# A change to a kernel

A Trainium2 kernel in raw Bass. Each change is traced through the code before it is run; then its result is given, and at the end why.

## The inputs

From the reference program:

~~~python
D_MODEL = 1024
BATCH = 1
SEQ = 256
DEPTH = 2
N_MIXERS = 2
N_META = 16
GRID_W = 64
NA_KH = 8
NA_KW = 16
NA_HEADS = 16
NA_HEAD_DIM = D_MODEL // NA_HEADS
DA_HEADS = 8
DA_HEAD_DIM = D_MODEL // (2 * DA_HEADS)
T5_BUCKETS = 32
T5_MAX_DIST = 128
Q_BLOCK = 128
D_FF = int(math.ceil(8 * D_MODEL / 3 / 128)) * 128
FFN_RES = 0.5
RMS_EPS = 1e-6
N_A_LAYERS = (DEPTH + 1) // 2
N_B_LAYERS = DEPTH // 2
DEPTH_2 = 1
CHUNK = 64
RW_HEADS = 8
RW_HEAD_DIM = 64
RW_WIDTH = RW_HEADS * RW_HEAD_DIM
RW_DECAY_LORA = 64
RW_AAA_LORA = 64
RW_GATE_LORA = 128
RW_GN_EPS = 64e-5
ML_HEADS = 4
ML_HEAD_DIM = 128
ML_WIDTH = ML_HEADS * ML_HEAD_DIM
ML_CONV = 4
ML_NORM_EPS = 1e-5
N_BRANCH = 2
PEER_HEADS = 8
PEER_KEYS = 128
PEER_EXPERTS = PEER_KEYS * PEER_KEYS
PEER_QDIM = 256
PEER_HALF = PEER_QDIM // 2
PEER_TOPK = 16
PEER_TOKEN_BLOCK = 128
RW_COLS = 3 * RW_WIDTH + RW_DECAY_LORA + RW_AAA_LORA + RW_GATE_LORA
ML_COLS = 4 * ML_WIDTH + 2 * ML_HEADS
GATE_COLS = N_BRANCH * D_MODEL
def setup_inputs(seed=0):
    out = dict(first_inputs(seed))
    for name, value in second_inputs(seed + 1).items():
        if name != "x":
            out[name + "_2"] = value
    return out
def setup_inputs(seed=0):
    import zlib
    import numpy as np
    out = dict(_drawn_inputs(seed))
    spreads = {}
    factors = {'da_subln_g': 4.03,
     'norm1_g_2': 6.213,
     'rw_a0_2': 6.694,
     'rw_k_k_2': 36.72,
     'rw_k_a_2': 5.085,
     'rw_gn_w_2': 64.0,
     'rw_gn_b_2': 64.0,
     'ml_conv_q_b_2': 200.0,
     'ml_conv_k_b_2': 200.0,
     'ml_b_i_2': 64.0,
     'ml_norm_w_2': 64.0,
     'gate_b_2': 8.0,
     'norm2_g_2': 50.24,
     'final_g_2': 21.571,
     'rw_w0_2': 4.647,
     'rw_w_up_2': 8.0,
     'ml_conv_q_w_2': 8.0,
     'ml_conv_k_w_2': 8.0,
     'ml_b_f_2': 21.501,
     'peer_w_q_2': 3.575,
     'peer_sub_keys_2': 3.46,
     'peer_u_2': 4.238,
     'peer_v_2': 3.545}
    for name, (base, spread) in spreads.items():
        noise = np.random.default_rng([zlib.crc32(name.encode()), seed]).standard_normal(out[name].shape)
        drawn = base * np.exp(spread * noise) if base else spread * noise
        out[name] = __import__('jax').numpy.asarray(drawn.astype(out[name].dtype))
    for name, factor in factors.items():
        out[name] = (out[name] * factor).astype(out[name].dtype)
    return out
~~~

## The kernel

This version passes the check below. Parts that the changes do not touch are left out, as marked.

~~~python
import math
from contextlib import ExitStack
import numpy as np
import concourse.bass as bass
from concourse import mybir
F32 = mybir.dt.float32
F32R = mybir.dt.float32r
U32 = mybir.dt.uint32
ALU = mybir.AluOpType
ACT = mybir.ActivationFunctionType
AX = mybir.AxisListType
P = 128
D = 1024
KD = D // P
SEQ = 256
META = 16
T = SEQ + META
# ... lines 18 to 25 left out
CH = 64
# ... lines 27 to 51 left out
SLOTS = 4
SLOT_COLS = 11 * P
COLUMNS = {}
_at = 0
for _name, _n in [("norm_g", 12 * 8), ("norm1_g", 8), ("norm2_g", 8), ("b_qk", 16), ("b_o", 8), ("mu", 14),
                  ("w0", 4), ("a0", 4), ("k_k", 4), ("k_a", 4), ("r_k", 4), ("cq_w", 16), ("cq_b", 4),
                  ("ck_w", 16), ("ck_b", 4), ("gate_b", 16), ("ml_w", 4), ("gn_w", 4), ("gn_b", 4),
                  ("subln", 1), ("eps", 1)]:
# ... lines 60 to 66 left out
        self.sem = sem
# ... lines 68 to 87 left out
    last, fills, first = [None] * SLOTS, [0] * SLOTS, 0
    for w in stream:
        w.first = first
        w.held = list(last)
        w.fills_before = list(fills)
# ... lines 93 to 117 left out
def program(nc, a, out, dump=None):
    dump = dump or {}
    with ExitStack() as whole:
        def sb_in(ctx, name, shape, dt=F32):
            return ctx.enter_context(nc.sbuf_tensor(name, shape, dt))
# ... lines 123 to 125 left out
        ring = sb_in(whole, "ring", [P, SLOTS, SLOT_COLS])
# ... lines 127 to 129 left out
        ones = sb_in(whole, "ones", [P, P])
        def col(name, i):
            return cols[:, COLUMNS[name][0] + i:COLUMNS[name][0] + i + 1]
        ring_full = [tally(f"ring_full_{s}") for s in range(SLOTS)]
# ... lines 134 to 137 left out
        hi_done, lo_done = tally("hi_done"), tally("lo_done")
# ... lines 139 to 143 left out
        W = {name: Weights(a[name], n) for name, n in marks.items()}
# ... lines 145 to 179 left out
        def pe_linear(pe, w, parts, rhs, kt, ntok, nbuf, bank0=0):
# ... lines 181 to 210 left out
META_BATCHES = [(0, 12), (12, 4)]
def first_block(nc, a, env):
    whole, sb_in, ps, h2, cols, W, col, ident, ones = (
        env[x] for x in ("whole", "sb_in", "ps", "h", "cols", "W", "col", "ident", "ones"))
    ring, ring_full, hi_done, lo_done, loaded = (env[x] for x in ("ring", "ring_full", "hi_done", "lo_done", "loaded"))
    V, A = nc.vector, nc.scalar
    def flags(*names):
        own.extend(nc.alloc_semaphore(name="f_" + n) for n in names)
        return own[-len(names):]
# ... lines 220 to 223 left out
    first = {name: W[name].first for name in stages}
# ... lines 225 to 232 left out
    used, taken = flags("used", "taken")
    (y_squared, y_summed, y_std, y_inv, h_new, x_hi, x_lo, h_squared, h_summed, h_std, h_inv) = flags(
        "y_squared", "y_summed", "y_std", "y_inv", "h_new", "x_hi", "x_lo", "h_squared", "h_summed", "h_std", "h_inv")
    h_raised, h_back, y_gathered, h_gathered, eps_squared = flags("h_raised", "h_back", "y_gathered", "h_gathered", "eps_squared")
    silued, producted, hidden_hi, hidden_lo = flags("silued", "producted", "hidden_hi", "hidden_lo")
    (inv_turned, inv_kept, q_scaled, scored, softened, exped, summed_up, normed, turned, turn_kept, pv_done, o_hi_done, o_lo_done) = flags(
        "inv_turned", "inv_kept", "q_scaled", "scored", "softened", "exped", "summed_up", "normed", "turned", "turn_kept", "pv_done",
        "o_hi_done", "o_lo_done")
    bias_in = flags("bias_in_0", "bias_in_1", "bias_in_2")
    meta_in, meta_zero, m_scored, m_shifted, m_exped, m_normed, m_turned, m_kept, m_pv, m_hi, m_lo = flags(
# ... lines 243 to 249 stand in the diff
        sb_in(ctx, "y_space", [P, KD, T])
        parts = [sb_in(ctx, "w_hi", [P, SLOTS, SLOT_COLS], F32R)]
        sb_in(ctx, "inv_space", [P, T])
        spare = sb_in(ctx, "spare", [P, (W_IN_PARTS_AT - (nc.sbuf_base - base)) // 4])
        x = [sb_in(ctx, f"x_{part}", [P, KD, T], F32R) for part in ("hi", "lo")]
# ... lines 255 to 257 left out
        sq = sb_in(ctx, "sq", [P, KD, T])
# ... lines 259 to 281 left out
        for part in ("hi", "lo"):
# ... lines 283 to 287 left out
        gated, silu, upped, product = (spots[name] for name in ("gated", "silu", "upped", "product"))
# ... lines 289 to 305 left out
            return t.rearrange("p (b t) -> p b t", t=P + META)[:, :, 0:P]
# ... lines 307 to 312 stand in the diff
        def ahead_of(b):
            return 3 if b in (1, 4) else 2
        def sp_program(sp):
            def item(n):
                if n >= SLOTS:
                    sp.wait_ge(lo_done.sem, n - SLOTS + 1)
                sp.dma_start(ring[:, n % SLOTS, 0:width[n]], source[n]).then_inc(ring_full[n % SLOTS].sem, 16)
            def bias_of(i, m):
                if m >= 3:
                    sp.wait_ge(softened, UNITS * i + 2 * m - 4)
                elif m == 0:
                    sp.wait_ge(used, first[("na_v", "da_v")[i]])
                nk = (176 * 2, T)[i]
                sp.dma_start(bias[:, m % 3, :, 0:nk], a[("na_bias", "da_bias")[i]][m]).then_inc(bias_in[m % 3], 16)
# ... lines 327 to 337 stand in the diff
                for i, kind in enumerate(("na", "da")):
                    ahead = n - qk_items[i]
                    if ahead == 0 and i == 0:
                        sp.wait_ge(used, first["na_v"])
# ... lines 342 to 349 left out
        def pe_program(pe):
            def products(slot, t, k, bank, ntok, rhs, start, stop):
                for n, (left, right) in enumerate(TERMS):
                    mm = nc.tensor.matmul(ps[:, bank, 0:ntok], parts[left][:, slot, t * P:(t + 1) * P], rhs[right][:, k, 0:ntok],
                                          start=start and n == 0, stop=stop and n == 2)
                return mm
# ... lines 356 to 366 left out
            def h_sum(b, k):
                pe.wait_ge(h_squared, KD * b + k + 1)
                mm = sum_of(7, sq[:, k, 0:stream(b)[1]], k == 0 and b == 0, k == KD - 1)
                if k == KD - 1:
                    mm.then_inc(h_summed, 1)
# ... lines 372 to 388 left out
            def side_by_side(n0, banks, k, ntok, rhs):
                for n, bank in enumerate(banks):
                    if k == 0:
                        pe.wait_ge(lo_done.sem, n0 + n + 1)
                    mm = products((n0 + n) % SLOTS, k, k, bank, ntok, rhs, k == 0, k == KD - 1)
                    if k == KD - 1:
                        mm.then_inc(used, 1)
            def ffn(n, b):
# ... lines 397 to 404 stand in the diff
                            pe.wait_ge(lo_done.sem, n0 + m + 1)
# ... lines 406 to 421 stand in the diff
                    whole_item(n0 + i, i % 6, ntok, x)
                    if i == 3 and b:
                        h_sum_gathered(b)
                n0, taken0 = first[f"down_{n}"], taken_before[f"down_{n}"]
# ... lines 426 to 439 left out
            def attention(i, b):
# ... lines 441 to 487 left out
                def scores(u):
# ... lines 489 to 656 left out
        def act_program(act):
            def split_hi(n):
                if n >= n_items:
                    ahead = n - n_items
                    act.wait_ge(ring_full[ahead].sem, 16 * (W["w_in"].fills_before[ahead] + 1))
                    act.wait_ge(used, first["down_3"])
                    A.activation(w_in_parts[0][:, ahead, :], ring[:, ahead, 0:D], ACT.Copy).then_inc(hi_done.sem, 1)
                    return
                act.wait_ge(ring_full[n % SLOTS].sem, 16 * (n // SLOTS + 1))
                if n >= SLOTS:
                    act.wait_ge(used, n - SLOTS + 1)
                A.activation(parts[0][:, n % SLOTS, 0:width[n]], ring[:, n % SLOTS, 0:width[n]], ACT.Copy).then_inc(hi_done.sem, 1)
# ... lines 669 to 675 left out
            def boundary(b, n_next):
                stem, ntok = stream(b)
# ... lines 678 to 684 left out
                if b in RAISED:
                    act.wait_ge(y_std, b)
                    if b == 5:
                        A.activation(to_rows(inv_h[:, 0:SEQ]), by_columns(std[:, 0:SEQ]), ACT.Square, scale=math.sqrt(EPS * D / P)).then_inc(eps_squared, 1)
                    else:
                        A.activation(inv_h[:, 0:T], std[:, 0:T], ACT.Square, scale=math.sqrt(EPS * D / P)).then_inc(eps_squared, 1)
                for k in range(KD):
                    if b:
                        act.wait_ge(h_new, KD * (b - 1) + k + 1)
# ... lines 694 to 704 stand in the diff
                act.wait_ge(h_summed, b + 1)
                if b:
                    A.activation(inv_h[:, 0:ntok], ps[:, 7, 0:ntok], ACT.Sqrt, scale=1.0 / D).then_inc(h_std, 1)
                else:
                    A.activation(inv_h[:, 0:ntok], ps[:, 7, 0:ntok], ACT.Sqrt, scale=1.0 / D, bias=eps).then_inc(h_std, 1)
# ... lines 710 to 739 left out
            def attention(i, b):
# ... lines 741 to 795 left out
                def meta_hi(batch):
                    h0, nh = META_BATCHES[batch]
# ... lines 798 to 843 left out
                n0 = first[f"{kind}_o"]
                for m in range(KD):
                    act.wait_ge(used, n0 + m + 1)
                    y_square(b + 1, m, (0, 1, 7, 2, 3, 4, 5, 0)[m], col("b_o", m) if local else None)
# ... lines 848 to 853 stand in the diff
            attention(0, 1)
# ... lines 855 to 858 left out
        def dve_program(dve):
            link = Chain(dve, Tally(v_link))
            def split_lo(n):
                if n >= n_items:
                    ahead = n - n_items
                    dve.wait_ge(hi_done.sem, n + 1)
                    dve.wait_ge(h_new, KD * 5)
                    V.tensor_tensor(w_in_parts[1][:, ahead, :], ring[:, ahead, 0:D], w_in_parts[0][:, ahead, :].bitcast(F32),
                                    ALU.subtract).then_inc(lo_done.sem, 1)
                    return
                dve.wait_ge(hi_done.sem, n + 1)
                V.tensor_tensor(parts[1][:, n % SLOTS, 0:width[n]], ring[:, n % SLOTS, 0:width[n]],
                                parts[0][:, n % SLOTS, 0:width[n]].bitcast(F32), ALU.subtract).then_inc(lo_done.sem, 1)
# ... lines 872 to 876 left out
            def lower(b, k):
                stem, ntok = stream(b)
# ... lines 879 to 901 left out
            def boundary(b, n_next):
                stem, ntok = stream(b)
# ... lines 904 to 924 left out
                def new_x(k):
                    dve.wait_ge(x_hi, KD * b + k + 1)
                    V.scalar_tensor_tensor(out=x[1][:, k, 0:ntok], in0=stem[:, k, 0:ntok], scalar=col(g_in(b)[0], g_in(b)[1] + k),
                                           in1=x[0][:, k, 0:ntok].bitcast(F32), op0=ALU.mult, op1=ALU.subtract).then_inc(x_lo, 1)
                if b:
                    new_h(0)
# ... lines 931 to 943 stand in the diff
                elif b:
                    gather_h_at_once(b)
                for n in range(n_next + 1, n_next + 1 + ahead_of(b)):
                    split_lo(n)
# ... lines 948 to 995 left out
            def attention(i, b):
# ... lines 997 to 1009 left out
                turned_at = 6 if local else 5
                for item in range(3, 8 if local else 6):
# ... lines 1012 to 1023 stand in the diff
                if local:
                    V.memset(meta_t[:, :], 0.0).then_inc(meta_zero, 1)
                else:
                    lam_rows = rows[:, ROWS_A["lambda"][0]:ROWS_A["lambda"][0] + 256].rearrange("p (a b c) -> p a b c", a=2, b=2)
                    link(V.tensor_tensor(sq[:, 0, 0:128].rearrange("p (a c) -> p a c", a=2), lam_rows[:, :, 0, :], lam_rows[:, :, 1, :], ALU.mult))
                    link(V.tensor_reduce(lam[:, 0:2], sq[:, 0, 0:128].rearrange("p (a c) -> p a c", a=2), AX.X, ALU.add))
# ... lines 1030 to 1085 left out
                def meta_shift(batch):
                    h0, nh = META_BATCHES[batch]
# ... lines 1088 to 1133 left out
                if not local:
# ... lines 1135 to 1145 left out
                    def scale_heads(quarter):
                        two = slice(2 * quarter, 2 * quarter + 2)
                        for tile in range(2):
                            part = o_tok[:, tile, 256 * quarter:256 * quarter + 256].rearrange("p (m c) -> p m c", c=P)
# ... lines 1150 to 1179 left out
                n0 = first[f"{kind}_o"]
                for m in range(KD):
                    take_y(b + 1, m, (0, 1, 7, 2, 3, 4, 5, 0)[m], 1.0, col("b_o", m) if local else None)
                    gather_y(b + 1, m)
# ... lines 1184 to 1189 stand in the diff
            ffn(1, 2)
            ffn(2, 3)
# ... lines 1192 to 1217 left out
def second_block(nc, a, out, env):
    h, stored = env["h"], env["stored"]
    dump = env["dump"]
    def save(name, src):
        if name in dump:
# ... lines 1223 to 1226 left out
                    sp.wait_ge(stored.sem, stored.at(16))
# ... lines 1228 to 1235 stand in the diff
N_SPLIT = 3
W_IN_PARTS_AT = 32 * 1024 + 64
# ... lines 1238 to 1262 stand in the diff
    V, A = nc.vector, nc.scalar
    w = W["w_in"]
    DV = P + 1
    AFTER, NOT_BEFORE, LEVEL, LEVEL_T, EYE = 0, 1, 2, 8, 9
    H4 = [P, 4, SEQ]
    def flags(*names):
        return [whole.enter_context(nc.semaphore("x_" + n)) for n in names]
    used, taken, x_hi, x_lo, squared, summed, rooted, inv_done, consts_in, link_v, link_a, zeroed = flags(
# ... lines 1271 to 1274 left out
    gates = sb_in(keep, "gates", [P, 16, SEQ])
    y_rw_at = nc.sbuf_base
    y_rw = [sb_in(keep, f"y_rw_{part}", H4, F32R) for part in ("hi", "lo")]
    y_ml_at = nc.sbuf_base
    y_ml = [sb_in(keep, f"y_ml_{part}", H4, F32R) for part in ("hi", "lo")]
    with ExitStack() as c:
# ... lines 1281 to 1319 left out
        state_new, state, rhs, sa = (sb_in(c, n, [P, 256]) for n in ("state_new", "state", "rw_rhs", "rw_sa"))
# ... lines 1321 to 1324 left out
        small = sb_in(c, "ml_small", [P, 16, 16])
# ... lines 1326 to 1331 stand in the diff
        k_bar, r, v = zs[:, 2:6, :], zs[:, 6:10, :], zs[:, 10:14, :]
# ... lines 1333 to 1337 left out
        mix = over("ml_mix", [P, 8, DV], ld_at)
        level_l = over("level_l", [P, NCH, 256], ldinv_at)
        ml_tok_k = over("ml_tok_k", [P, 8, P], a_at)
        so = over("ml_so", H4, kk_at)
# ... lines 1342 to 1346 left out
        scores, scores_t = over("ml_scores", [P, 8, CH], ldinv_at), over("ml_scores_t", [P, 8, CH], ldinv_at + 8 * CH * 4)
# ... lines 1348 to 1358 left out
        before, until = ld[:, :, :, 0:CH], ld[:, :, :, 1:CH + 1]
# ... lines 1360 to 1387 left out
        def pe_program(pe):
            def products(n, k, bank):
                for j, (left, right) in enumerate(TERMS):
                    mm = nc.tensor.matmul(ps[:, bank, 0:SEQ], parts[left][:, n % N_SPLIT, k * P:(k + 1) * P], x[right][:, k, :],
                                          start=(k == 0 and j == 0), stop=(k == KD - 1 and j == 2))
                return mm
            def x_sum(k):
                pe.wait_ge(squared, k + 1)
                mm = nc.tensor.matmul(ps[:, 7, 0:SEQ], ones[:, :], sq[:, k, :], start=(k == 0), stop=(k == KD - 1))
                if k == KD - 1:
                    mm.then_inc(summed, 1)
            def tile(slot):
                pe.wait_ge(lo_done.sem, w.first + slot + 1)
# ... lines 1401 to 1406 stand in the diff
                pe.wait_ge(consts_in, 16 * 9)
# ... lines 1408 to 1430 left out
            def turn(n):
# ... lines 1432 to 1614 left out
            def phase(name):
                what, *n = name.split()
                n = [int(t) for t in n]
                if what == "lora":
                    lora()
                elif what == "kk_sum":
                    kk_sum()
                elif what == "kk":
                    kk_wide()
                elif what == "turn":
                    turn(*n)
                elif what == "bonus":
                    bonus()
                elif what == "prod":
                    prod(*n)
                elif what == "inv":
                    inv_step(*n)
                elif what == "rec":
                    rec(*n)
                elif what == "gn_back":
                    gn_back()
                elif what == "if_in":
                    if_in()
                elif what == "if_cum":
                    if_cum()
                elif what == "if_wide":
                    if_wide()
                elif what == "v_turn":
                    ml_turn(ml_v, (s["shift_done"], 1), s["v_turned"])
                elif what == "k_turn":
                    ml_turn(ml_k, (s["v_kept"], 2), s["k_turned"])
                elif what == "scores":
                    qk()
                elif what == "s_turn":
                    s_turn()
                elif what == "state":
                    local(*n)
                elif what == "mix":
                    mix_in(*n)
                elif what == "ln_back":
                    ln_back()
# ... lines 1656 to 1675 left out
        def act_program(act):
            link = Chain(act, Tally(link_a))
            def split_hi(n):
                if n >= w.n:
                    return
                act.wait_ge(ring_full[n % SLOTS].sem, 16 * (w.fills_before[n % SLOTS] + n // SLOTS + 1))
                if n >= N_SPLIT:
                    act.wait_ge(used, n - N_SPLIT + 1)
                A.activation(parts[0][:, n % N_SPLIT, :], ring[:, n % SLOTS, 0:D], ACT.Copy).then_inc(hi_done.sem, 1)
# ... lines 1685 to 1729 left out
            def turn(n):
# ... lines 1731 to 1743 left out
            def rec(ch, hop):
# ... lines 1745 to 1747 left out
            def gn_mean():
                act.wait_ge(s["gn_centred"], 1)
                A.activation(t1[:, :, :], y[:, :, :], ACT.Square).then_inc(s["gn_squared"], 1)
            def gn_var():
                act.wait_ge(s["gn_var"], 1)
                A.activation(rw_small[:, 1, :], rw_small[:, 1, :], ACT.Sqrt).then_inc(s["gn_root"], 1)
            def gn_back():
# ... lines 1755 to 1758 left out
            def rw_out():
# ... lines 1760 to 1762 left out
            def silu():
# ... lines 1764 to 1766 left out
            def if_in():
# ... lines 1768 to 1771 left out
            def if_exp():
# ... lines 1773 to 1778 left out
            def v_turn():
                for n in range(2):
                    act.wait_ge(s["v_turned"], n + 1)
                    A.activation(ml_tok_v[:, 4 * n:4 * n + 4, 0:P], ps[:, 6 + n, :].rearrange("p (g v) -> p g v", g=4), ACT.Copy).then_inc(s["v_kept"], 1)
            def k_turn():
                for n in range(2):
                    act.wait_ge(s["k_turned"], n + 1)
                    A.activation(ml_tok_k[:, 4 * n:4 * n + 4, :].rearrange("p g v -> p (g v)"), ps[:, 6 + n, :], ACT.Copy, scale=float(P) ** -0.5).then_inc(s["k_kept"], 1)
# ... lines 1787 to 1795 stand in the diff
                act.wait_ge(s["ln_var"], 1)
                A.activation(tmp, tmp, ACT.Sqrt).then_inc(s["ln_root"], 1)
            def ml_out():
                for two in range(2):
                    act.wait_ge(s["ml_out"], two + 1)
                    A.activation(y_ml[0][:, 2 * two:2 * two + 2, :], so[:, 2 * two:2 * two + 2, :], ACT.Copy).then_inc(s["ml_hi"], 1)
# ... lines 1802 to 1808 left out
            def phase(name):
# ... lines 1810 to 1841 left out
                elif what == "if_exp":
                    if_exp()
                elif what == "v_turn":
                    v_turn()
                elif what == "k_turn":
# ... lines 1847 to 1852 stand in the diff
                    ln_var()
                elif what == "ml_out":
                    ml_out()
                elif what == "gates":
                    gate_sigmoid(*n)
            for k in range(KD):
                act.wait_ge(h_new, k + 1)
                A.activation(x[0][:, k, :], h[:, k, :], ACT.Copy, scale=col("norm1_g", k)).then_inc(x_hi, 1)
                A.activation(sq[:, k, :], h[:, k, :], ACT.Square).then_inc(squared, 1)
            split_hi(3)
# ... lines 1863 to 1869 stand in the diff
                    phase(name)
        def tile_mu(slot):
            return W_IN_ORDER[slot]
        def dve_program(dve):
            link = Chain(dve, Tally(link_v))
            def split_lo(n):
                if n >= w.n:
                    return
                dve.wait_ge(hi_done.sem, w.first + n + 1)
                V.tensor_tensor(parts[1][:, n % N_SPLIT, :], ring[:, n % SLOTS, 0:D], parts[0][:, n % N_SPLIT, :].bitcast(F32),
                                ALU.subtract).then_inc(lo_done.sem, 1)
# ... lines 1881 to 1994 left out
            def rec(ch, hop):
# ... lines 1996 to 2010 left out
            def gn_mean():
# ... lines 2012 to 2014 left out
                V.tensor_tensor(flat(y), flat(y), wide(mean), ALU.subtract).then_inc(s["gn_centred"], 1)
            def gn_var():
# ... lines 2017 to 2022 stand in the diff
            def rw_out():
                for two in range(2):
                    part = (slice(None), slice(2 * two, 2 * two + 2), slice(None))
# ... lines 2026 to 2031 stand in the diff
                    V.tensor_tensor(y_rw[1][part], yn[part], y_rw[0][part].bitcast(F32), ALU.subtract)
            def if_in():
# ... lines 2034 to 2037 left out
            def if_cum():
                dve.wait_ge(s["soft"], 1)
                V.scalar_tensor_tensor(out=c2(lf), in0=f_pre, scalar=0.0, in1=c2(tmp), op0=ALU.min, op1=ALU.subtract).then_inc(s["lf_ready"], 1)
            def if_wide():
# ... lines 2042 to 2046 left out
            def if_max():
# ... lines 2048 to 2059 left out
            def if_exp():
# ... lines 2061 to 2076 left out
            def k_weigh():
# ... lines 2078 to 2100 left out
            def ln_mean():
                dve.wait_ge(s["den_abs"], 1)
                link(V.tensor_tensor(den, den, floor, ALU.max))
                link(V.reciprocal(inv_den, den))
                link(V.tensor_tensor(ml_y[:, :, :], mix[:, :, 0:P], over_v(inv_den), ALU.mult))
                link(V.tensor_reduce(inv_den, ml_y[:, :, :], AX.X, ALU.add))
                link(V.tensor_scalar(inv_den, inv_den, 1.0 / P, None, ALU.mult))
                V.tensor_tensor(ml_y[:, :, :], ml_y[:, :, :], over_v(inv_den), ALU.subtract).then_inc(s["ln_centred"], 1)
            def ln_var():
# ... lines 2110 to 2115 stand in the diff
            def ml_out():
                dve.wait_ge(s["ln_back"], 1)
                dve.wait_ge(s["so_done"], 1)
                for hd in range(MH):
                    m, e = divmod(hd, 2)
                    done = V.scalar_tensor_tensor(out=so[:, hd, :], in0=ps[:, 6 + e, 256 * m:256 * m + 256], scalar=col("ml_w", hd), in1=so[:, hd, :],
# ... lines 2122 to 2127 stand in the diff
                    V.tensor_tensor(y_ml[1][part], so[part], y_ml[0][part].bitcast(F32), ALU.subtract)
            def constants():
# ... lines 2130 to 2137 left out
            def phase(name):
# ... lines 2139 to 2163 left out
                    inv_step(*n)
                elif what == "rec":
# ... lines 2166 to 2171 stand in the diff
                    rw_out()
                elif what == "if_in":
                    if_in()
                elif what == "if_cum":
                    if_cum()
# ... lines 2177 to 2212 left out
            split_lo(3)
            dve.wait_ge(rooted, 1)
# ... lines 2215 to 2227 stand in the diff
                sp_program(sp)
# ... lines 2229 to 2233 left out
                act_program(act)
# ... lines 2235 to 2250 stand in the diff
        "used", "gated", "merged_sum", "merged_hi", "merged_lo", "h_new", "x_hi", "x_lo", "squared", "summed", "rooted", "inv_done",
        "q_taken", "tok_ready", "tok_hi")
    with ExitStack() as c:
        tok = [inputs["tok_hi"], inputs["tok_lo"]]
        iota_k, q, keys = (inputs[n] for n in ("iota_k", "queries", "sub_keys"))
# ... lines 2256 to 2262 stand in the diff
        normed = sb_in(c, "normed", [P, KD, SEQ])
        std, inv = sb_in(c, "std_q", [P, SEQ]), sb_in(c, "inv_q", [P, SEQ])
# ... lines 2265 to 2269 left out
        def pe_program(pe):
# ... lines 2271 to 2294 left out
            def h_sum(n):
                pe.wait_ge(squared, n + 1)
                mm = nc.tensor.matmul(ps[:, 4, 0:SEQ], ones[:, :], sq[:, NEW_H[n], :], start=(n == 0), stop=(n == KD - 1))
                if n == KD - 1:
                    mm.then_inc(summed, 1)
# ... lines 2300 to 2329 left out
        def act_program(act):
            def split_hi(n):
                if n >= w.n:
                    return
                act.wait_ge(ring_full[n % SLOTS].sem, 16 * (w.fills_before[n % SLOTS] + n // SLOTS + 1))
                if n >= NB:
                    act.wait_ge(used, n - NB + 1)
                A.activation(parts[0][:, n % NB, :], ring[:, n % SLOTS, 0:D], ACT.Copy).then_inc(hi_done.sem, 1)
            def high_part(n):
                k = NEW_H[n]
                act.wait_ge(h_new, n + 1)
                A.activation(x[0][:, k, :], h[:, k, :], ACT.Copy, scale=col("norm2_g", k)).then_inc(x_hi, 1)
                A.activation(sq[:, k, :], h[:, k, :], ACT.Square).then_inc(squared, 1)
# ... lines 2343 to 2350 stand in the diff
                if kind == "P":
                    act.wait_ge(merged_sum, m + 1)
                    A.activation(merged[0][:, m, :], total[:, m % 2, :], ACT.Copy).then_inc(merged_hi, 1)
# ... lines 2354 to 2364 left out
        def dve_program(dve):
            def split_lo(n):
                if n >= w.n:
                    return
                dve.wait_ge(hi_done.sem, w.first + n + 1)
                V.tensor_tensor(parts[1][:, n % NB, :], ring[:, n % SLOTS, 0:D], parts[0][:, n % NB, :].bitcast(F32), ALU.subtract).then_inc(lo_done.sem, 1)
            def merge(m):
# ... lines 2372 to 2374 left out
                for side in range(2):
                    last = V.tensor_tensor(branch[:, m % 2, side, :], ps[:, m % 2, 256 * side:256 * side + 256], gates[:, 8 * side + m, :], ALU.mult)
# ... lines 2377 to 2384 left out
            def low_part(n):
                k = NEW_H[n]
# ... lines 2387 to 2394 stand in the diff
                dve.wait_ge(used, item + 1)
# ... lines 2396 to 2442 left out
def peer(nc, a, out, env, save, inputs, past_inputs):
    sb_in, tally, ps, h, ring, W, ident, ones = (env[x] for x in ("sb_in", "tally", "ps", "h", "ring", "W", "ident", "ones"))
    loaded, stored, v_step, mm_done, evac = (env[x] for x in ("loaded", "stored", "v_step", "mm_done", "evac"))
    ring_full, load_stage = (env[x] for x in ("ring_full", "load_stage"))
    lo_done, hi_done = env["lo_done"], env["hi_done"]
    take_hi, take_lo, pe_linear, col = (env[x] for x in ("take_hi", "take_lo", "pe_linear", "col"))
    V, A = nc.vector, nc.scalar
# ... lines 2450 to 2452 left out
    def flags(*names):
        return [tally("peer_" + n) for n in names]
    with ExitStack() as ctx:
# ... lines 2456 to 2499 left out
        with nc.Block() as block:
# ... lines 2501 to 2599 left out
            def _(dve):
# ... lines 2601 to 2605 left out
                for tb in range(2):
# ... lines 2607 to 2624 left out
                    for at, a0, rows, width in PAIR_BLOCKS:
                        shape = [P, PH, rows, width]
                        last = V.tensor_tensor(cand[:, :, at:at + rows * width].rearrange("p h (a b) -> p h a b", b=width),
# ... lines 2628 to 2660 left out
                for tb in range(2):
                    last = V.tensor_tensor(sel[:, tb, 2, :].rearrange("p (h k) -> p h k", h=PH), best[:, tb, :, :],
# ... lines 2663 to 2863 left out
    branches = [weight_tiles(i[name][0]).reshape(KD, P, 4 * P) for name in ("p_rw_2", "p_ml_2")]
# ... lines 2865 to 2902 left out
~~~

## The check

Each version is built for the chip and then run in the instruction-level simulator with its race detector on. The run must end, and the outputs must be finite and agree with the reference within bounds. A version can fail by a data race, a semaphore race, a deadlock, NaN or inf, wrong values, a read of memory that it has not written, or a refusal by the build. The simulator fills memory that was never written with NaN and refuses most reads of bytes that still belong to an earlier tile.

## Change 1, to the kernel above

~~~diff
--- before.py
+++ after.py
@@ -243,7 +243,7 @@
         "meta_in", "meta_zero", "m_scored", "m_shifted", "m_exped", "m_normed", "m_turned", "m_kept", "m_pv", "m_hi", "m_lo")
     h_in = flags("h_in_0", "h_in_1", "h_in_2", "h_in_3")
     small_in, ones_in, rows_in, v_link, lam_in, lam_out = flags("small_in", "ones_in", "rows_in", "v_link", "lam_in", "lam_out")
-    o_taken, sub_squared, sub_std, sub_scaled, o_turned, late_v = flags("o_taken", "sub_squared", "sub_std", "sub_scaled", "o_turned", "late_v")
+    o_taken, sub_squared, sub_std, sub_scaled, o_turned, late_v, warm_in = flags("o_taken", "sub_squared", "sub_std", "sub_scaled", "o_turned", "late_v", "warm_in")
     with ExitStack() as ctx:
         base = nc.sbuf_base
         y, inv_y, w_in_parts = handed_on(nc, base)
@@ -307,6 +307,8 @@
         def unit(u):
             return u // 2, u % 2
         LATE_BANKS = (6, 7, 0)
+        FIRST_SPLITS = {0: 0, 2: 1, 7: 2}
+        FIRST_TILES = ((0, (0, 1, 2)), (1, (0, 1, 2)), (0, (3, 4, 5, 6, 7)), (1, (3, 4, 5, 6, 7)), (2, range(KD)))
         EARLY_HEADS = 6
         def gathered_by(b):
             return sum(KD - 1 if n in (1, 4) else 2 for n in range(1, b + 1))
@@ -327,11 +329,12 @@
             sp.dma_start(cols[:, :], a["cols"]).then_inc(small_in, 16)
             sp.dma_start(h[:, 0:2, 0:T], a["h0"][:, 0:2, :]).then_inc(h_in[0], 16)
             item(0)
-            sp.dma_start(ones[:, :], a["ones"]).then_inc(ones_in, 16)
+            sp.dma_start(h[:, 2:4, 0:T], a["h0"][:, 2:4, :]).then_inc(h_in[1], 16)
             item(1)
-            for n in (1, 2, 3):
+            for n in (2, 3):
                 sp.dma_start(h[:, 2 * n:2 * n + 2, 0:T], a["h0"][:, 2 * n:2 * n + 2, :]).then_inc(h_in[n], 16)
             item(2)
+            sp.dma_start(ones[:, :], a["ones"]).then_inc(ones_in, 16)
             item(3)
             sp.dma_start(ident[:, :], a["ident"]).then_inc(loaded.sem, 16)
             for n in range(SLOTS, n_items):
@@ -397,8 +400,18 @@
                 ntok = tokens_of(n)
                 n0, taken0 = first[f"gate_up_{n}"], taken_before[f"gate_up_{n}"]
                 if b == 0:
+                    for m, ks in FIRST_TILES:
+                        pe.wait_ge(lo_done.sem, m + 1)
+                        for k in ks:
+                            pe.wait_ge(x_hi, k + 1)
+                            pe.wait_ge(x_lo, k + 1)
+                            mm = products(m, k, k, m, ntok, x, k == 0, k == KD - 1)
+                        if ks[-1] == KD - 1:
+                            mm.then_inc(used, 1)
                     pe.wait_ge(ones_in, 16)
-                for k in range(KD):
+                    for k in range(KD):
+                        h_sum(b, k)
+                for k in range(KD if b else 0):
                     pe.wait_ge(x_hi, KD * b + k + 1)
                     for m in range(3):
                         if k == 0:
@@ -406,16 +419,12 @@
                         for left in range(2):
                             nc.tensor.matmul(ps[:, m, 0:ntok], parts[left][:, (n0 + m) % SLOTS, k * P:(k + 1) * P], x[0][:, k, 0:ntok],
                                              start=(k == 0 and left == 0), stop=False)
-                    if k and b == 0:
-                        h_sum(b, k - 1)
                     pe.wait_ge(x_lo, KD * b + k + 1)
                     for m in range(3):
                         mm = nc.tensor.matmul(ps[:, m, 0:ntok], parts[0][:, (n0 + m) % SLOTS, k * P:(k + 1) * P], x[1][:, k, 0:ntok],
                                               start=False, stop=(k == KD - 1))
                         if k == KD - 1:
                             mm.then_inc(used, 1)
-                if b == 0:
-                    h_sum(b, KD - 1)
                 for i in range(3, 2 * KF):
                     if i >= 6:
                         pe.wait_ge(taken, taken0 + i - 5)
@@ -694,11 +703,17 @@
                     elif k % 2 == 0:
                         act.wait_ge(h_in[k // 2], 16)
                     A.activation(x[0][:, k, 0:ntok], stem[:, k, 0:ntok], ACT.Copy, scale=col(g_in(b)[0], g_in(b)[1] + k)).then_inc(x_hi, 1)
-                    if b == 0 and k in (0, 1, 2):
-                        split_hi(k)
+                    if b == 0:
+                        if k in FIRST_SPLITS:
+                            split_hi(FIRST_SPLITS[k])
+                        continue
                     A.activation(sq[:, k, 0:ntok], stem[:, k, 0:ntok], ACT.Square).then_inc(h_squared, 1)
                     if k == 3:
                         split_hi(n_next)
+                if b == 0:
+                    for k in range(KD):
+                        A.activation(sq[:, k, 0:ntok], stem[:, k, 0:ntok], ACT.Square).then_inc(h_squared, 1)
+                    split_hi(n_next)
                 if b:
                     for n in range(n_next + 1, n_next + 1 + ahead_of(b)):
                         split_hi(n)
@@ -848,6 +863,8 @@
                     if m + 1 < KD:
                         split_hi(n0 + m + 4)
                 boundary(b + 1, n0 + KD + 3)
+            act.wait_ge(warm_in, 1)
+            A.activation(spare[:, 1:2], spare[:, 0:1], ACT.Sqrt)
             act.wait_ge(small_in, 16)
             boundary(0, 3)
             ffn(0, 0)
@@ -931,13 +948,13 @@
                     new_h(1)
                 for k in range(KD):
                     new_x(k)
-                    if b == 0 and k in (0, 1, 2):
-                        split_lo(k)
+                    if b == 0 and k in FIRST_SPLITS:
+                        split_lo(FIRST_SPLITS[k])
                     if b and k + 2 < KD:
                         new_h(k + 2)
                     if b in (1, 4) and k:
                         gather_h(b, k - 1)
-                    if k == (KD - 1 if b in (2, 3, 5) else 3):
+                    if k == (KD - 1 if b in (0, 2, 3, 5) else 3):
                         split_lo(n_next)
                 if b in (1, 4):
                     gather_h(b, KD - 1)
@@ -1012,12 +1029,15 @@
                     if item == turned_at:
                         dve.wait_ge(inv_turned, i + 1)
                         V.tensor_copy(inv_tok[:, 0:3], ps[0:96, 6, 0:3]).then_inc(inv_kept, 1)
-                    split_lo(n0 + item + 4)
+                    if local or item < turned_at:
+                        split_lo(n0 + item + 4)
                     if item == turned_at:
                         dve.wait_ge(inv_kept, i + 1)
                         dve.wait_ge(rows_in, 16 * (i + 1))
                         for tile in range(3):
                             take_v(tile, 0)
+                    if not local and item == turned_at:
+                        split_lo(n0 + item + 4)
                 dve.wait_ge(used, n0 + (8 if local else 6))
                 for tile in range(3):
                     take_v(tile, 1)
@@ -1184,6 +1204,7 @@
                     if m + 1 < KD:
                         split_lo(n0 + m + 4)
                 boundary(b + 1, n0 + KD + 3)
+            V.memset(spare[:, 0:1], 1.0).then_inc(warm_in, 1)
             boundary(0, 3)
             ffn(0, 0)
             attention(0, 1)
@@ -1228,8 +1249,8 @@
             stored.advance(16)
     inputs, past_inputs = experts_inputs(nc, nc.sbuf_base)
     with ExitStack() as branches:
-        y_rw, y_ml, gates = mixers(nc, a, env, branches)
-        project(nc, a, env, (y_rw, y_ml), gates, inputs, past_inputs)
+        y_rw, y_ml, gates, project_parts = mixers(nc, a, env, branches, past_inputs)
+        project(nc, a, env, (y_rw, y_ml), gates, inputs, past_inputs, project_parts)
     save("h2", h[:, :, 0:SEQ])
     peer(nc, a, out, env, save, inputs, past_inputs)
 W_IN_ORDER = [12, 13, 4, 5, 6, 7, 0, 1, 2, 3] + list(range(8, 12)) + list(range(14, Z_TILES))
@@ -1238,25 +1259,27 @@
 LAST_INV_AT = KD * T * 4 + SLOTS * SLOT_COLS * 4
 EARLY_ROWS = 5
 PE_AT = {6: ["lora"], 8: ["kk_sum"], 10: ["kk"], 15: ["prod 0", "bonus"], 16: ["prod 1"], 17: ["prod 2"], 18: ["prod 3", "turn 0"],
-         19: ["turn 1"], 20: ["turn 2"], 21: ["if_in"], 23: ["if_cum"], 25: ["if_wide"], 28: ["v_turn"], 29: ["k_turn"], 31: ["scores"],
-         33: ["s_turn"], 34: ["state 0"], 35: ["state 1"], 36: ["state 2"], 37: ["mix 0"], 38: ["mix 1"], 39: ["mix 2"], 40: ["mix 3"],
-         43: ["gn_back", "ln_back"]}
+         19: ["turn 1"], 20: ["turn 2"], 21: ["if_in"], 23: ["if_cum"], 25: ["if_wide"], 28: ["v_turn"], 29: ["k_turn"], 30: ["scores"],
+         31: ["s_turn"], 32: ["state 0"], 33: ["state 1"], 34: ["state 2"], 34.5: ["mix 0"], 35: ["mix 1"], 35.5: ["mix 2"], 36: ["mix 3"],
+         38: ["gn_back"], 40: ["ln_back"]}
 ACT_AT = {3: ["lora_in"], 6: ["kk_sum", "lora"], 8: ["kk_root"], 9: ["decay"], 18: ["turn 0"], 19: ["turn 1"], 20: ["turn 2"], 21: ["if_in"],
-          22: ["silu"], 27: ["if_exp"], 28: ["v_turn"], 29: ["k_turn", "so"], 33: ["s_turn"], 39: ["gates 0 9"], 40: ["gn_mean"],
-          41: ["ln_mean", "gn_var", "ln_var"], 43: ["gn_back"], 44: ["gates 9 14", "rw_out", "ml_out"], 46: ["gates 14 16"]}
+          22: ["silu"], 27: ["if_exp"], 28: ["v_turn"], 29: ["k_turn", "so"], 31: ["s_turn"], 34: ["gn_mean"], 35: ["gn_var"], 36: ["ln_abs"],
+          37: ["ln_mean"], 38: ["ln_var", "gn_back"], 39: ["rw_out"], 40: ["gates 0 10"], 41: ["ml_out"], 44: ["gates 10 14"], 46: ["gates 14 16"]}
 DVE_AT = {4: ["constants"], 7: ["decay"], 8: ["kk_sum"], 9: ["kk_root"], 10: ["kk"], 11: ["hats_a"], 12: ["hats_b"], 13: ["hats_k"], 14: ["hats_r"],
           15: ["prod 0", "bonus"], 16: ["prod 1"], 17: ["prod 2"], 18: ["prod 3"], 21: ["if_in"], 22: ["if_cum"], 23: ["if_wide"],
-          26: ["if_max"], 27: ["if_exp"], 31: ["scores"], 32: ["k_weigh"], 34: ["state 0"], 35: ["state 1"], 36: ["state 2"],
-          37: ["mix 0"], 38: ["mix 1"], 39: ["mix 2"], 40: ["mix 3", "gn_mean"], 41: ["ln_mean", "gn_var", "ln_var"], 43: ["rw_out"], 44: ["ml_out"]}
+          26: ["if_max"], 27: ["if_exp"], 30: ["scores"], 31: ["k_weigh"], 32: ["state 0"], 33: ["state 1"], 34: ["state 2", "gn_mean"],
+          34.5: ["mix 0"], 35: ["mix 1", "gn_var"], 35.5: ["mix 2"], 36: ["mix 3", "gn_done"], 37: ["ln_mean"], 38: ["ln_var"], 39: ["ln_done", "rw_out"],
+          40: ["rw_low"], 41: ["ml_out"], 42: ["ml_low"]}
 for _n in range(11):
     for _at in (PE_AT, ACT_AT, DVE_AT):
         _at.setdefault(18 + _n, []).append(f"inv {_n}")
 for _n in range(12):
     for _at in (PE_AT, ACT_AT, DVE_AT):
-        _at.setdefault(28 + _n, []).insert(0, f"rec {_n // 3} {_n % 3}")
+        _at.setdefault(28 + _n / 2, []).insert(0, f"rec {_n // 3} {_n % 3}")
 N_SLOTS = 47
+PROJECT_AHEAD, NEXT_AT = 4, 43
 AHEAD = 5
-def mixers(nc, a, env, keep):
+def mixers(nc, a, env, keep, past_inputs):
     whole, sb_in, ps, h, cols, W, col, ident, ones = (
         env[x] for x in ("whole", "sb_in", "ps", "h", "cols", "W", "col", "ident", "ones"))
     ring, ring_full, hi_done, lo_done, load_stage = (env[x] for x in ("ring", "ring_full", "hi_done", "lo_done", "load_stage"))
@@ -1326,6 +1349,9 @@
         def over(name, shape, at, dt=F32):
             return nc.alloc_sbuf_tensor_at(name, shape, dt, offset=at)
         y_first, inv_first, parts = env["handed"]
+        w_next = W["project"]
+        next_parts = [nc.alloc_sbuf_tensor_at(f"project_ahead_{part}", [P, PROJECT_AHEAD, D], F32R, offset=past_inputs + n * PROJECT_AHEAD * D * 4)
+                      for n, part in enumerate(("hi", "lo"))]
         sq = over("sq_b", [P, KD, SEQ], base + KD * T * 4)
         lm = over("lm", [P, NCH, 2, 256], y_rw_at)
         ml_state = over("ml_state", [P, 16, DV], y_ml_at)
@@ -1401,6 +1427,9 @@
                 if slot >= AHEAD:
                     pe.wait_ge(taken, max(slot - 1, AHEAD) if slot > AHEAD + 1 else 2)
                 for k in range(KD):
+                    if k == KD // 2:
+                        for name in PE_AT.get(slot - 0.5, ()):
+                            phase(name)
                     mm = products(slot, k, bank_of(slot))
                 mm.then_inc(used, 1)
             def lora():
@@ -1787,9 +1816,10 @@
             def s_turn():
                 act.wait_ge(s["s_turned"], 1)
                 A.activation(scores_t[:, :, :].rearrange("p g t -> p (g t)"), ps[:, 7, :], ACT.Copy).then_inc(s["s_kept"], 1)
-            def ln_mean():
+            def ln_abs():
                 act.wait_ge(s["mixed"], 4)
                 A.activation(den, mix[:, :, P], ACT.Abs).then_inc(s["den_abs"], 1)
+            def ln_mean():
                 act.wait_ge(s["ln_centred"], 1)
                 A.activation(ml_tok_k[:, :, :], ml_y[:, :, :], ACT.Square).then_inc(s["ln_squared"], 1)
             def ln_var():
@@ -1847,6 +1877,8 @@
                     k_turn()
                 elif what == "s_turn":
                     s_turn()
+                elif what == "ln_abs":
+                    ln_abs()
                 elif what == "ln_mean":
                     ln_mean()
                 elif what == "ln_var":
@@ -1863,7 +1895,15 @@
             act.wait_ge(summed, 1)
             A.activation(std[:, :], ps[:, 7, 0:SEQ], ACT.Sqrt, scale=1.0 / D, bias=col("eps", 0)).then_inc(rooted, 1)
             split_hi(4)
+            def next_hi(n):
+                act.wait_ge(ring_full[n % SLOTS].sem, 16 * (w_next.fills_before[n % SLOTS] + 1))
+                act.wait_ge(used, NEXT_AT)
+                A.activation(next_parts[0][:, n, :], ring[:, n % SLOTS, 0:D], ACT.Copy).then_inc(hi_done.sem, 1)
             for slot in range(N_SLOTS):
+                for name in ACT_AT.get(slot - 0.5, ()):
+                    phase(name)
+                if 0 <= slot - NEXT_AT < PROJECT_AHEAD:
+                    next_hi(slot - NEXT_AT)
                 if slot < Z_TILES:
                     tile(slot)
                 for name in ACT_AT.get(slot, ()):
@@ -2017,6 +2057,7 @@
                 dve.wait_ge(s["gn_squared"], 1)
                 link(V.tensor_reduce(var, flat(t1), AX.X, ALU.add))
                 V.tensor_scalar(var, var, 1.0 / CH, GN_EPS, ALU.mult, ALU.add).then_inc(s["gn_var"], 1)
+            def gn_done():
                 dve.wait_ge(s["gn_root"], 1)
                 link(V.reciprocal(mean, var))
                 V.tensor_tensor(flat(y), flat(y), wide(mean), ALU.mult).then_inc(s["gn_done"], 1)
@@ -2026,6 +2067,7 @@
                     dve.wait_ge(s["gn_scaled"], 2 * two + 2)
                     link(V.tensor_tensor(yn[part], yn[part], bv[part], ALU.add))
                     V.tensor_tensor(yn[part], yn[part], g_f[part], ALU.mult).then_inc(s["rw_y"], 1)
+            def rw_low():
                 for two in range(2):
                     part = (slice(None), slice(2 * two, 2 * two + 2), slice(None))
                     dve.wait_ge(s["rw_hi"], two + 1)
@@ -2110,6 +2152,7 @@
                 dve.wait_ge(s["ln_squared"], 1)
                 link(V.tensor_reduce(inv_den, ml_tok_k[:, :, :], AX.X, ALU.add))
                 V.tensor_scalar(tmp, inv_den, 1.0 / P, LN_EPS, ALU.mult, ALU.add).then_inc(s["ln_var"], 1)
+            def ln_done():
                 dve.wait_ge(s["ln_root"], 1)
                 link(V.reciprocal(inv_den, tmp))
                 V.tensor_tensor(ml_y[:, :, :], ml_y[:, :, :], over_v(inv_den), ALU.mult).then_inc(s["ln_done"], 1)
@@ -2122,6 +2165,7 @@
                                                   op0=ALU.mult, op1=ALU.mult)
                     if e:
                         done.then_inc(s["ml_out"], 1)
+            def ml_low():
                 for two in range(2):
                     part = (slice(None), slice(2 * two, 2 * two + 2), slice(None))
                     dve.wait_ge(s["ml_hi"], two + 1)
@@ -2166,6 +2210,14 @@
                     rec(*n)
                 elif what == "gn_mean":
                     gn_mean()
+                elif what == "gn_done":
+                    gn_done()
+                elif what == "rw_low":
+                    rw_low()
+                elif what == "ln_done":
+                    ln_done()
+                elif what == "ml_low":
+                    ml_low()
                 elif what == "gn_var":
                     gn_var()
                 elif what == "rw_out":
@@ -2215,13 +2267,20 @@
             V.reciprocal(inv[:, :], std[:, :]).then_inc(inv_done, 1)
             split_lo(4)
             dve.wait_ge(inv_done, 1)
+            def next_lo(n):
+                dve.wait_ge(hi_done.sem, w_next.first + n + 1)
+                V.tensor_tensor(next_parts[1][:, n, :], ring[:, n % SLOTS, 0:D], next_parts[0][:, n, :].bitcast(F32), ALU.subtract).then_inc(lo_done.sem, 1)
             for slot in range(N_SLOTS):
+                for name in DVE_AT.get(slot - 0.5, ()):
+                    phase(name)
                 if slot < Z_TILES:
                     tile(slot)
                 for name in DVE_AT.get(slot, ()):
                     phase(name)
                 if slot >= 2:
                     split_lo(slot + N_SPLIT)
+                if 0 <= slot - NEXT_AT < PROJECT_AHEAD:
+                    next_lo(slot - NEXT_AT)
         with nc.Block() as block:
             @block.sync
             def _(sp):
@@ -2235,16 +2294,16 @@
             @block.vector
             def _(dve):
                 dve_program(dve)
-    return y_rw, y_ml, gates
+    return y_rw, y_ml, gates, next_parts
 PROJECT = ["P0", "P1", "P2", "A0", "P3", "P4", "A1", "P5", "P6", "A2", "P7", "B4", "A3", "B5", "B6", "B7"] + [f"Q{i}" for i in range(16)]
 NEW_H = [4, 0, 1, 2, 3, 5, 6, 7]
 Q_BANKS = (5, 6, 7, 0, 1, 2, 3)
-def project(nc, a, env, y, gates, inputs, past_inputs):
+def project(nc, a, env, y, gates, inputs, past_inputs, parts):
     whole, sb_in, ps, h, W, col, ones = (env[x] for x in ("whole", "sb_in", "ps", "h", "W", "col", "ones"))
     ring, ring_full, hi_done, lo_done, load_stage, loaded = (env[x] for x in ("ring", "ring_full", "hi_done", "lo_done", "load_stage", "loaded"))
     V, A = nc.vector, nc.scalar
     w = W["project"]
-    NB = 4
+    NB = PROJECT_AHEAD
     def flags(*names):
         return [whole.enter_context(nc.semaphore("j_" + n)) for n in names]
     used, gated, merged_sum, merged_hi, merged_lo, h_new, x_hi, x_lo, squared, summed, rooted, inv_done, q_taken, tok_ready, tok_hi = flags(
@@ -2256,7 +2315,8 @@
         merged = [sb_in(c, f"merged_{part}", [P, KD, SEQ], F32R) for part in ("hi", "lo")]
         branch = sb_in(c, "branch", [P, 2, 2, SEQ])
         sb_in(c, "inputs_space", [P, (past_inputs - nc.sbuf_base) // 4])
-        parts = [sb_in(c, f"project_{part}", [P, NB, D], F32R) for part in ("hi", "lo")]
+        assert nc.sbuf_base == past_inputs
+        sb_in(c, "project_space", [P, 2, NB, D])
         x = [sb_in(c, f"x_q_{part}", [P, KD, SEQ], F32R) for part in ("hi", "lo")]
         total = sb_in(c, "branch_sum", [P, 2, SEQ])
         sq = sb_in(c, "sq_q", [P, KD, SEQ])
@@ -2343,8 +2403,6 @@
             def high_token(k):
                 act.wait_ge(tok_ready, k + 1)
                 A.activation(tok[0][:, k, :], normed[:, k, :], ACT.Copy).then_inc(tok_hi, 1)
-            for n in range(NB):
-                split_hi(n)
             at = 0
             for item, name in enumerate(PROJECT[:16]):
                 kind, m = name[0], int(name[1:])
@@ -2387,8 +2445,6 @@
                 dve.wait_ge(x_hi, n + 1)
                 V.scalar_tensor_tensor(out=x[1][:, k, :], in0=h[:, k, :], scalar=col("norm2_g", k), in1=x[0][:, k, :].bitcast(F32), op0=ALU.mult,
                                        op1=ALU.subtract).then_inc(x_lo, 1)
-            for n in range(NB):
-                split_lo(n)
             at = 0
             for item, name in enumerate(PROJECT[:16]):
                 kind, m = name[0], int(name[1:])
~~~

### Trace

1. Hunks in order.
- First block: new semaphore `warm_in`; `FIRST_SPLITS` and `FIRST_TILES`.
- SP: `h_in[1]` load moved before item 1; `ones` moved after item 2.
- PE, b == 0: banks 0-2 in split k ranges, then all `h_sum` into bank 7.
- ACT and DVE boundary 0: splits at k = 0, 2, 7; squares after all `x_hi`.
- ACT and DVE start: warm-up through `spare[:, 0:2]`.
- DVE attention, non-local: last `split_lo` after `take_v`.
- Second block: `past_inputs` passed in; the `PE_AT`, `ACT_AT` and `DVE_AT` schedules tightened with half slots; `gn` and `ln` phases cut in two; `next_parts`, `next_hi` and `next_lo` at slots 43-46.
- `project`: uses those parts and drops its first four splits.

2. First PE tiles. Tile (0; 0,1,2) waits `lo_done` 1 and `x_hi`, `x_lo` 1..3. Tile (1; 0,1,2) waits `lo_done` 2. DVE runs new_x(0), split_lo(0), new_x(1), new_x(2), split_lo(1), so both arrive. Then k = 3..7 for tiles 0 and 1, then tile 2 with `lo_done` 3 from split_lo(2) at k = 7. `start` falls only on k == 0 and n == 0 per bank. Groups in banks 0 and 1 are open together, but `first_mm` clears only its own bank's bits, as the Trainium skill's PSUM page states. `ks[-1] == KD - 1` gives `used` 1, 2, 3, and `range(KD)[-1]` is 7.

3. Do ACT and DVE lock there? ACT does x_hi 0, split 0, x_hi 1, 2, split 1, x_hi 3..7, split 2, eight squares, then `split_hi(n_next)` with n_next = 3. DVE at k = 7 does split_lo(2), then split_lo(3), which needs `hi_done` 4. That needs ACT's squares and the load of item 3, which wait on nothing from DVE. `h_sum` gets `h_squared` 1..8, then `h_summed` 1. Item 4 on SP needs `lo_done` 1, which is available. `ones` is waited for before `h_sum`. Each `h_in[k // 2]` wait still meets its own DMA. No cycle.

4. Warm-up. Is `spare` wide enough? y_space 8*272*4 = 8704 bytes; w_hi 4*1408*4 = 22528; inv_space 1088; sum 32320. `W_IN_PARTS_AT` is 32832, leaving 512 bytes, or 128 columns. Columns 0 and 1 exist. DVE writes column 0, `warm_in` reaches 1, and ACT reads column 0 and writes column 1. Later users of `spare` are left out; any DVE work after new_x(0) waits `x_hi`, which ACT increments after the warm-up instruction on its strict FIFO.

5. Moved `split_lo(n0 + 9)`. Before, its `hi_done` wait implied `used` at n0+6 before `take_v(tile, 0)`. Now split_lo(n0+8) implies `used` n0+5, and `inv_turned` and `rows_in` are waited for too. Half 1 still waits `used` n0+6 explicitly. The body of `take_v` is left out. PE needs item n0+9 only after the V items, so the delay closes no visible ring. The point at which SP issues the rows is left out.

6. Half slots. `28 + _n / 2` gives 28.0, 28.5, ..., 33.5; float 28.0 finds key 28, and insertion at index 0 keeps rec first. PE runs slot-0.5 inside tile(slot) at k = 4; ACT and DVE run it before tile(slot). Take 28.5: PE is inside tile 29, needing `taken` 28 and `lo_done` for split 29, made by DVE at slot 26. DVE reaches 28.5 after tile(28), its phases and split_lo(31); split_hi(31) needs `used` 29, which tile 28 gives. Nothing waits on unfinished tile 29. The last half slot is 35.5, inside tile 36. `W_IN_ORDER` ends with the gate tiles, and 36 is still a real tile. Every "rec" is called once.

7. Order of the norm phases.
- gn: DVE gn_mean 34, ACT gn_mean 34, DVE gn_var 35, ACT gn_var 35, DVE gn_done 36, PE gn_back 38, ACT gn_back 38, DVE rw_out 39, ACT rw_out 39, DVE rw_low 40.
- ln: DVE mix 3 at 36 gives `mixed` 4, ACT ln_abs 36, DVE ln_mean 37, ACT ln_mean 37, DVE ln_var 38, ACT ln_var 38, DVE ln_done 39, PE ln_back 40, DVE ml_out 41, ACT ml_out 41, DVE ml_low 42.
- Same-slot pairs: ACT ln_var precedes gn_back at 38 and needs only DVE 38. DVE at 39 does ln_done, then rw_out, needing `ln_root` and `gn_scaled`, both from ACT 38. No inversion. The new names `gn_done`, `rw_low`, `ln_done`, `ml_low` and `ln_abs` are all dispatched.

8. Overlays under the new times. `scores` shares bytes with `level_l`; inv 10 is at 28 and scores at 30, and PE finishes matmuls in program order, so DVE's evacuation follows. `mix` sits on `ld`, which is last read in `hats_r` at DVE slot 14; mixes start at 34.5, still after it. `lm` lies in y_rw, which ACT writes at 39. `ml_state` lies in y_ml, written at 41 after the mixes. Where `t1` lies, and which banks `gn_back` uses, is left out.

9. Gates. The last 16 of the order are slots 30..45. "gates 0 10" at 40 needs slot 39; 10-14 at 44 needs 43; 14-16 at 46 needs 45. All are reached.

10. Early splits. next_hi(0) at ACT slot 43 waits `ring_full[0]` at 16*(fills_before+1) and `used` 43, met by tile 42. Before it, `hi_done` must have counted all w_in tiles: DVE's split_lo(slot + 3) at slot 42 is tile 45, so next_lo(0) at 43 waits w_next.first+1 in the right order. Next loops run n = 0..3 at slots 43..46, matching N_SLOTS = 47. Who fills the ring? The mixers' SP body is left out and the diff leaves it alone; whether it already loads project tiles is not shown. If it did not, ACT would stop here.

11. Bytes of `next_parts`. 2*4*1024*4 = 32768 bytes from `past_inputs`. In `project`, `project_space` [P, 2, NB, D] covers the same 32768, and hi at +0 and lo at +16384 match the old placing, so x and later buffers do not move. What mixer buffers lie at `past_inputs` cannot be formed from the printed lines. ACT has passed ml_out, but DVE's ml_low at 42 (reading `so`) is not ordered before next_hi(0); this matters only if `so` overlaps.

12. `project` without its first splits: `lo_done` already holds first+4, and later split_hi(n) with n >= 4 waits `used` n-3 of project's own counter. Counts continue without a gap.

13. Weighing. No printed line gives a certain fault. The riskiest access is next_hi's write at `past_inputs` during live mixers, guarded by `act.wait_ge(used, NEXT_AT)`; its overlap and the ring fill rest on unseen lines. The forecast is that the version passes, with an overlay race or a hang at slot 43 as the remaining risks.

Verdict before the run: it passes the check (chance of passing: 72 in 100).

### Result

The version passed the check. It also gave the right result on a Trainium2 chip.

## Why change 1 passed

A near version read memory that it had not written, or went out of bounds:

~~~text
RuntimeError: Attempt to read data for sbuf tensor project_hi (id: 126) accessed memory that's potentially conflicting with
  - project_ahead_hi_14708 (line 1353, 
~~~

From that version to this one:

~~~diff
--- before.py
+++ after.py
@@ -1250,6 +1250,6 @@
     inputs, past_inputs = experts_inputs(nc, nc.sbuf_base)
     with ExitStack() as branches:
-        y_rw, y_ml, gates = mixers(nc, a, env, branches, past_inputs)
-        project(nc, a, env, (y_rw, y_ml), gates, inputs, past_inputs)
+        y_rw, y_ml, gates, project_parts = mixers(nc, a, env, branches, past_inputs)
+        project(nc, a, env, (y_rw, y_ml), gates, inputs, past_inputs, project_parts)
     save("h2", h[:, :, 0:SEQ])
     peer(nc, a, out, env, save, inputs, past_inputs)
@@ -2295,9 +2295,9 @@
             def _(dve):
                 dve_program(dve)
-    return y_rw, y_ml, gates
+    return y_rw, y_ml, gates, next_parts
 PROJECT = ["P0", "P1", "P2", "A0", "P3", "P4", "A1", "P5", "P6", "A2", "P7", "B4", "A3", "B5", "B6", "B7"] + [f"Q{i}" for i in range(16)]
 NEW_H = [4, 0, 1, 2, 3, 5, 6, 7]
 Q_BANKS = (5, 6, 7, 0, 1, 2, 3)
-def project(nc, a, env, y, gates, inputs, past_inputs):
+def project(nc, a, env, y, gates, inputs, past_inputs, parts):
     whole, sb_in, ps, h, W, col, ones = (env[x] for x in ("whole", "sb_in", "ps", "h", "W", "col", "ones"))
     ring, ring_full, hi_done, lo_done, load_stage, loaded = (env[x] for x in ("ring", "ring_full", "hi_done", "lo_done", "load_stage", "loaded"))
@@ -2316,5 +2316,6 @@
         branch = sb_in(c, "branch", [P, 2, 2, SEQ])
         sb_in(c, "inputs_space", [P, (past_inputs - nc.sbuf_base) // 4])
-        parts = [sb_in(c, f"project_{part}", [P, NB, D], F32R) for part in ("hi", "lo")]
+        assert nc.sbuf_base == past_inputs
+        sb_in(c, "project_space", [P, 2, NB, D])
         x = [sb_in(c, f"x_q_{part}", [P, KD, SEQ], F32R) for part in ("hi", "lo")]
         total = sb_in(c, "branch_sum", [P, 2, SEQ])
~~~

The place most easily broken is the handover of the first four project splits. `next_hi` and `next_lo` write them in `mixers` under the names `project_ahead_hi` and `project_ahead_lo`. `project` then starts without its own first four splits, so its first matmuls read what was written before.

The near version dropped those splits too, but kept `parts = [sb_in(c, f"project_{part}", ...)]`. By size that allocation starts at `past_inputs` and covers the same 2*4*1024*4 = 32768 bytes, with lo 16384 above hi. Its bytes were nevertheless owned by `project_ahead_hi`, and the message names exactly this pair: a read of `project_hi` conflicting with `project_ahead_hi`.

The rule comes from the check and its message: most reads are refused while the bytes still belong to an earlier tile, even where the addresses agree.

This version returns `next_parts` and passes it in as `parts`, so writer and reader use one tensor. `sb_in(c, "project_space", [P, 2, NB, D])` only reserves the bytes so that `x` comes after them, and `assert nc.sbuf_base == past_inputs` fixes the place. No chip run of the near version is shown; with equal addresses the fault is likely one of the checker only.

The trace in hindsight. The forecast was right. Step 11 came nearest: it recounted 32768 bytes and the 16384 offset, and set `project_space` on them. It compared addresses only and never said that writer and reader must share one tensor, which is what separates the two versions; step 1 merely notes that `project` "uses those parts".



Steps 4, 5, 8, 10 and 11 left doubts on unprinted lines: later users of `spare`, the body of `take_v`, the place of `t1`, the ring fill by SP, and the mixer buffers at `past_inputs`. Step 9 took slots 30..45 as gates with `Z_TILES` unprinted. The pass settles these for the simulator: no stop at slot 43 and no reported overlay race. The chip run adds a right result there.

To carry over. When a change moves the first writes of a buffer into an earlier block, check that the later block reads through the same tensor and only reserves its space; most reads through a second name are refused by the simulator while the bytes still belong to the first, even at equal addresses.
